# A change to a kernel

A Trainium2 kernel in Tile for eight cores. Each change is traced through the code before it is run; then its result is given, and at the end why.

## The inputs

From the reference program:

~~~python
D_MODEL = 2048
BATCH = 1
SEQ = 256
DEPTH = 1
GRID_W = 64
CTX_LEN = 256
N_MIXERS = 3
CHUNK = 64
EPS = 1e-6
GATE_CLIP = 30.0
FFN_HIDDEN = -(-8 * D_MODEL // (3 * 256)) * 256
HG_DK = 128
HG_HEADS = D_MODEL // HG_DK
HG_KEY_W = HG_HEADS * HG_DK
HG_DV = D_MODEL // HG_HEADS
HG_VAL_W = HG_HEADS * HG_DV
GLA_HEADS = 4
GLA_KEY_W = D_MODEL // 2
GLA_VAL_W = D_MODEL
GLA_DK = GLA_KEY_W // GLA_HEADS
GLA_DV = GLA_VAL_W // GLA_HEADS
GLA_GATE_RANK = 16
GLA_GATE_NORM = 16.0
DN_DK = 128
DN_DV = 128
DN_QK_HEADS = D_MODEL // 128
DN_V_HEADS = 2 * DN_QK_HEADS
DN_KEY_W = DN_QK_HEADS * DN_DK
DN_VAL_W = DN_V_HEADS * DN_DV
DN_QKV_W = 2 * DN_KEY_W + DN_VAL_W
CONV_K = 5
N_HG = (DEPTH + N_MIXERS - 1) // N_MIXERS
N_GLA = (DEPTH + N_MIXERS - 2) // N_MIXERS
N_DN = DEPTH // N_MIXERS
kernel_name = "hybrid_bidir_hgrn2_gla_deltanet_dit"
~~~

The reference program's inputs, by name, type and shape, before any split over the cores:

~~~text
x: bfloat16 [1, 256, 2048]
c: bfloat16 [1, 2048]
ctx: bfloat16 [1, 256, 2048]
c_ctx: bfloat16 [2048]
w_ada: bfloat16 [1, 2048, 12288]
b_ada: bfloat16 [1, 12288]
norm_mix: bfloat16 [1, 2048]
norm_ffn: bfloat16 [1, 2048]
hg_lb_logits: bfloat16 [1, 2048]
hg_w_in: bfloat16 [1, 2048, 6144]
hg_w_f: bfloat16 [1, 2, 2048, 2048]
hg_o_norm: bfloat16 [1, 128]
hg_w_o: bfloat16 [1, 2048, 2048]
gla_w_in: bfloat16 [0, 2048, 6144]
gla_w_g1: bfloat16 [0, 2, 2048, 16]
gla_w_g2: bfloat16 [0, 2, 16, 1024]
gla_b_g: bfloat16 [0, 2, 1024]
gla_o_norm: bfloat16 [0, 512]
gla_w_o: bfloat16 [0, 2048, 2048]
dn_w_in: bfloat16 [0, 2048, 12288]
dn_conv: bfloat16 [0, 5, 8192]
dn_w_b: bfloat16 [0, 2, 2048, 32]
dn_w_a: bfloat16 [0, 2, 2048, 32]
dn_a_log: bfloat16 [0, 2, 32]
dn_dt_bias: bfloat16 [0, 2, 32]
dn_o_norm: bfloat16 [0, 128]
dn_w_o: bfloat16 [0, 4096, 2048]
ffn_w_gate: bfloat16 [1, 2048, 5632]
ffn_w_up: bfloat16 [1, 2048, 5632]
ffn_w_down: bfloat16 [1, 5632, 2048]
final_norm: bfloat16 [2048]
~~~

## The kernel

This version passes the check below. Parts that the changes do not touch are left out, as marked.

~~~python
import numpy as np
import concourse.bass as bass
from concourse import mybir
from concourse.bass import ds
from contextlib import ExitStack
F32 = mybir.dt.float32
BF16 = mybir.dt.bfloat16
U8 = mybir.dt.uint8
ACT = mybir.ActivationFunctionType
ALU = mybir.AluOpType
ALL = ("core_a", "core_b", "hbm")
EPS = 1e-6
D = 2048
KT = 16
GROUPS = [list(range(8))]
PIECES = (256, 256, 192)
ROWB = 16
ROWF = 28
def input_shard_spec():
    return {
        "hg_w_f": (None, None, None, ALL),
        "hg_w_o": (None, None, ALL),
        "ffn_w_gate": (None, None, ALL),
        "ffn_w_up": (None, None, ALL),
        "ffn_w_down": (None, ALL, None),
    }
# ... lines 27 to 33 left out
def kernel(tc, ins, outs):
# ... lines 35 to 37 left out
    V, S, G, T, P = nc.vector, nc.scalar, nc.gpsimd, nc.tensor, nc.sync
    E = mybir.EngineType
    def col(g):
        return ds(pid * 256 + g * 2048, 256)
    masks_d = nc.inline_tensor(_masks(), name="lvl_masks")
    ident_d = nc.inline_tensor(np.eye(128, dtype=np.float32), name="ident32")
    def after(dma, op):
        tc.add_manual_dep(dma.ins, op.ins.name, mybir.DependencyInfo(mybir.DependencyClass.Sync, mybir.DependencyReason.DATA), reason="hold the load behind the exchange")
    with ExitStack() as es:
        pool = es.enter_context(tc.sbuf_pool(name="sb", bufs=1))
        ps = es.enter_context(tc.psum_pool(name="ps", bufs=1))
        def at(shape, dt, name, o):
            return pool.tile(shape, dt, name=name, tag=name, offset=o)
        def nbytes(shape, dt):
            n = mybir.dt.size(dt)
            for d in shape[1:]:
                n *= d
            return (n + 31) // 32 * 32
        class Region:
            def __init__(self, start, end):
                self.o, self.end = start, end
            def __call__(self, shape, dt, name):
                o = self.o
                self.o += nbytes(shape, dt)
                assert self.o <= self.end, (name, self.o, self.end)
                return at(shape, dt, name, o)
        def psb(shape, dt, name, tag):
            return ps.tile(shape, dt, name=name, tag=tag, bufs={"big": 4, "tp": 2, "sm": 2}[tag])
        K = 1024
        r1 = 0
        r2 = 41152
        r2end = r2 + 41 * K
# ... lines 70 to 73 left out
        new = Region(r6 + 8 * K, 191 * K)
# ... lines 75 to 80 left out
        r2b = R2.o
# ... lines 82 to 84 left out
        aTl = [R3([128, 4, 256], BF16, f"aTl{i}") for i in range(4)]
        R4 = Region(r4, r5)
        ada = [R4([128, KT, 256], BF16, f"ada{g}") for g in range(4)]
        junk = [at([128, D], BF16, f"junk{i}", r5 + i * 4 * K) for i in range(2)]
        wo = at([128, KT, 256], BF16, "wo", r6)
        vr1 = new([32, 128], BF16, "vr1")
        vr = new([30, 128], BF16, "vr")
        vc1 = new([128, 32], F32, "vc1")
        vc = new([128, 30], F32, "vc")
        sg2 = new([128, 32], F32, "sg2")
        s2 = new([128, KT, 2], BF16, "s2")
        ident32 = new([128, 128], F32, "ident32s")
        ident = new([128, 128], BF16, "ident")
        ones32 = new([128, 128], F32, "ones32")
        inv16 = new([128, 1], BF16, "inv16")
        lvl = new([128, 7, 128], U8, "lvl")
        scr = new([128, 1], F32, "scr")
        sjunk = new([128, 8], F32, "sjunk")
        scr2 = new([128, 1], F32, "scr2")
        mhalf = new([128, 2], F32, "mhalf")
        rows = new([128, 8], F32, "rows")
        modall = new([128, 8, 8], F32, "modall")
        modA = new([128, KT, 2], F32, "modA")
        modB = new([128, KT, 2], F32, "modB")
        ss = [new([128, 2], F32, f"ss{j}") for j in range(2)]
        xown = new([128, 2, 256], BF16, "xown")
        xT = new([128, 2, 256], BF16, "xT")
        onb = new([128, 128], BF16, "onb")
        fnb = new([128, 256], F32, "fnb")
        fnr = new([128, 256], BF16, "fnr")
        bcol = new([128, 8], F32, "bcol")
        A4 = new([128, 2], F32, "A4")
        dg5 = new([128, 2, 128], BF16, "dg5")
        hb = [new([128, 2, 128], BF16, f"hb{t}") for t in range(2)]
        man = es.enter_context(tc.manual_schedule(engines={E.PE, E.Activation, E.DVE, E.Pool, E.SP}))
        vc_ctx = ins["ctx"][0].rearrange("(j p) d -> j p d", p=128)
        xl = ins["x"][0].rearrange("(j p) d -> j p d", p=128)
        S.dma_start(out=vr1[0:16, :], in_=ins["c"][0, :].rearrange("(k p) -> k p", p=128))
        S.dma_start(out=vr1[16:32, :], in_=ins["c_ctx"][:].rearrange("(k p) -> k p", p=128))
        S.dma_start(out=ident32[:], in_=ident_d[:, :])
# ... lines 125 to 132 left out
        def load_wf(i):
            return [P.dma_start(out=wf[i][:, d], in_=ins["hg_w_f"][0, d, 512 * i:512 * i + 512, :].rearrange("(k p) c -> p k c", p=128)) for d in range(2)]
# ... lines 135 to 137 left out
        G.tensor_tensor(scr2[:], scr2[:], mhalf[:, 0:1], ALU.pow)
        G.dma_start(out=vr[0:16, :], in_=ins["norm_mix"][0, :].rearrange("(k p) -> k p", p=128))
        for t in range(2):
            G.dma_start(out=vr[ROWB + 6 * t:ROWB + 6 * t + 6, :], in_=ins["b_ada"][0].rearrange("(g r) -> g r", g=6)[:, ds(pid * 256 + t * 128, 128)])
        G.dma_start(out=vr[ROWF:ROWF + 2, :], in_=ins["norm_ffn"][0, col(0)].rearrange("(t p) -> t p", p=128))
        V.memset(ones32[:], 1.0)
        V.memset(inv16[:], 1.0 / D)
        def rsqrt(t):
            G.tensor_tensor(t, t, mhalf[0:t.shape[0], 0:t.shape[1]], ALU.pow)
        def sum8(dst, src):
            n = dst.shape[0]
            V.tensor_tensor_reduce(sjunk[0:n], src, ones32[0:n, 0:8], 1.0, EPS, ALU.mult, ALU.add, dst)
            rsqrt(dst)
        def columns(dst, src, n):
            p_ = psb([128, n], BF16, "pcol", "tp")
            T.transpose(p_[:], src[:], ident[0:n, 0:n])
            V.tensor_copy(dst[:], p_[:])
        def norm(i):
            V.tensor_tensor_reduce(junk[1][:], xr[2 * i][:], xr[2 * i][:], 1.0 / D, EPS, ALU.mult, ALU.add, ss[i][:, 0:1])
# ... lines 157 to 174 left out
        def ctx_tile(i):
            pt = psb([128, 4, 256], BF16, "pt", "tp" if i < 2 else "big")
            transposes(i, 0, pt)
            if i % 2 == 0:
                V.tensor_copy(aTc[i][:], pt[:])
            else:
                S.copy(aTc[i][:], pt[:])
# ... lines 182 to 187 left out
        prc = [psb([128, 2, 2], F32, f"prc{ct}", "sm") for ct in range(2)]
        def prow(g):
            for i in range(2):
                for ct in range(2):
                    for k in range(8 * i, 8 * i + 8):
                        T.matmul(prc[ct][:, g, :], lhsT=ada01[g][i][:, k % 8, ct * 128:(ct + 1) * 128], rhs=s2[:, k, :], start=(k == 0), stop=(k == KT - 1))
        bias = vc[:, ROWB:ROWB + 12].rearrange("p (t g) -> p g t", g=6)
        prow(0)
        for i in range(3):
            ctx_tile(i)
        columns(vc, vr, 30)
        prow(1)
        rv = rows[:].rearrange("p (g t w) -> p g t w", g=2, t=2)
        for ct in range(2):
            last = V.tensor_tensor(rv[:, :, ct], prc[ct][:], bias[:, 0:2, ct].unsqueeze(2).to_broadcast([128, 2, 2]), ALU.add)
        ctx_tile(3)
        with tc.collective(replica_groups=GROUPS, shared_outs=[modall[:]], sems=1) as cc:
            (recv,) = cc.sems
            n = cc.remote_dma_broadcast_einops(modall[:], rows[:], remote_sem=recv, repeat="R p f -> S p R f")
            cc.wait_inc(recv, n, acquire=[modall[:]])
        after(load_wf(1)[1], last)
        load_wf(2)
# ... lines 210 to 213 left out
        P.dma_start(out=wq[:], in_=wi[:, :, col(0)])
        P.dma_start(out=wvg[:, :, 0:256], in_=wi[:, :, col(1)])
        P.dma_start(out=wvg[:, :, 256:512], in_=wi[:, :, col(2)])
        P.dma_start(out=xown[:], in_=ins["x"][0].rearrange("(j p) d -> p j d", p=128)[:, :, col(0)])
        P.dma_start(out=lvl[:], in_=masks_d[:, :, :])
        P.dma_start(out=onb[:], in_=ins["hg_o_norm"][0:1, :].to_broadcast([128, 128]))
        P.dma_start(out=fnr[:], in_=ins["final_norm"][col(0)].unsqueeze(0).to_broadcast([128, 256]))
        for j in range(3):
            P.dma_start(out=ada[j][:], in_=wa[:, :, col(2 + j)])
        P.dma_start(out=wo[:], in_=ins["hg_w_o"][0].rearrange("(k p) c -> p k c", p=128))
        P.dma_start(out=ada[3][:], in_=wa[:, :, col(5)])
        mv = modall[:].rearrange("p r (g t w) -> p r g t w", g=2, t=2)
# ... lines 226 to 228 left out
        V.scalar_tensor_tensor(mA, mv[:, :, 1], 1.0, nmv, ALU.add, ALU.mult)
        def modulate(dst, src, k, w, dve):
            a, b = modA[:, k, w:w + 1], modB[:, k, w:w + 1]
            if dve:
# ... lines 233 to 235 left out
        B = Region(r2, r2end)
# ... lines 237 to 240 left out
        pz = [psb([128, 512], F32, f"pz{i}", "big") for i in range(4)]
        def zmm(k, hd, lat):
            hh, d = hd // 2, hd % 2
            a = (aTl if lat else aTc)[k // 4][:, k % 4, :]
            T.matmul(pz[hd][:, lat * 256:lat * 256 + 256], lhsT=wf[k // 4][:, d, k % 4, hh * 128:(hh + 1) * 128], rhs=a, start=(k == 0), stop=(k == KT - 1))
# ... lines 246 to 287 left out
        B = Region(r2b, r2end)
# ... lines 289 to 291 left out
        gs = B([128, 2, 256], F32, "gs")
# ... lines 293 to 296 left out
        X = [B([128, 2, 256], BF16, f"X{h}") for h in range(2)]
        Y = [B([128, 2, 256], BF16, f"Y{h}") for h in range(2)]
        ks = [B([128, 256], BF16, f"ks{h}") for h in range(2)]
        Ad = [B([128, 2, 128], BF16, f"Ad{h}") for h in range(2)]
        Ao = [B([128, 2, 128], BF16, f"Ao{h}") for h in range(2)]
        tots = [[B([128, 2, 256 >> l], F32, f"tot{h}{l}") for l in range(1, 8)] for h in range(2)]
        ss4 = [B([128, 2], F32, f"ss4{h}") for h in range(2)]
        sqo = B([128, 128], BF16, "sqo")
        og = [B([128, 2, 128], BF16, f"og{j}") for j in range(2)]
        oT = [B([128, 256], BF16, f"oT{j}") for j in range(2)]
        V.memset(zer[:], 0.0)
        def decay(hd):
# ... lines 309 to 319 left out
        def total(h, l):
            tl = tot(h, l - 1).rearrange("p a (b w) -> p a b w", w=2)
            (V if l < 4 else G).tensor_tensor(tot(h, l), tl[:, :, :, 0], tl[:, :, :, 1], ALU.mult)
        pq = {}
        def qmm(hh, k0, k1):
            if k0 == 0:
                pq[hh] = psb([128, 256], F32, "pq", "sm")
            for k in range(k0, k1):
                T.matmul(pq[hh][:], lhsT=wq[:, k, hh * 128:(hh + 1) * 128], rhs=aTl[k // 4][:, k % 4, :], start=(k == 0), stop=(k == KT - 1))
            if k1 == KT:
                S.activation(qs[:, hh, :], pq[hh][:], ACT.Sigmoid)
                V.scalar_tensor_tensor(q[:, hh, :], pq[hh][:], 128.0 ** -0.5, qs[:, hh, :], ALU.mult, ALU.mult)
        qmm(0, 0, KT)
        def tree_init(h):
            fl, kl = f[:, 2 * h:2 * h + 2, 256:512], kk_[:, 2 * h:2 * h + 2, 256:512]
            S.copy(X[h][:, 1, :], kl[:, 1, :])
            S.copy(Y[h][:, 0, :], kl[:, 0, :])
            V.tensor_tensor(X[h][:, 0, :], q[:, h, :], fl[:, 0, :], ALU.mult)
            V.tensor_tensor(Y[h][:, 1, :], q[:, h, :], fl[:, 1, :], ALU.mult)
            V.tensor_tensor(ks[h][:], kl[:, 0, :], kl[:, 1, :], ALU.add)
            total(h, 1)
        def tree_diag(h):
            pd = psb([128, 2, 128], F32, "pl", "tp")
            for j in range(2):
                sl = slice(j * 128, (j + 1) * 128)
                T.matmul(pd[:, j, :], lhsT=ks[h][:, sl], rhs=q[:, h, sl], start=True, stop=True)
            V.tensor_tensor(Ad[h][:], pd[:], ident[:].unsqueeze(1).to_broadcast([128, 2, 128]), ALU.mult)
        def tree_level(h, l):
            H = 1 << l
# ... lines 349 to 385 left out
        po = {}
        def o_raw(h):
            e = slice(h * 128, (h + 1) * 128)
            p_ = po[h] = psb([128, 2, 128], F32, f"po{h}", "sm")
            for j in range(2):
                sl = slice(j * 128, (j + 1) * 128)
                T.matmul(p_[:, j, :], lhsT=X[h][:, 0, sl], rhs=st[:, 2 * h, :], start=True, stop=False)
                T.matmul(p_[:, j, :], lhsT=Y[h][:, 1, sl], rhs=st[:, 2 * h + 1, :], start=False, stop=False)
                T.matmul(p_[:, j, :], lhsT=Ad[h][:, j, :], rhs=vt[:, 2 + j, e], start=False, stop=False)
                T.matmul(p_[:, j, :], lhsT=Ao[h][:, 1 - j, :], rhs=vt[:, 3 - j, e], start=False, stop=True)
            for j in range(2):
                S.activation(sqo[:], p_[:, j, :], ACT.Square, scale=128.0 ** -0.5, accum_out=ss4[h][:, j:j + 1])
            V.tensor_scalar(ss4[h][:], ss4[h][:], EPS, None, ALU.add)
            rsqrt(ss4[h][:])
        def o_gate(j):
            for h in range(2):
                V.scalar_tensor_tensor(og[j][:, h, :], po[h][:, j, :], ss4[h][:, j:j + 1], gs[:, j, h * 128:(h + 1) * 128], ALU.mult, ALU.mult)
        def o_out(j):
            pot = psb([128, 2, 128], BF16, "pot", "tp")
            for h in range(2):
                T.transpose(pot[:, h, :], og[j][:, h, :], ident[:])
            return S.copy(oT[j][:], pot[:].rearrange("p h t -> p (h t)"))
        tree_init(0)
        stream = [(0.53, lambda k=k: qmm(1, k, k + 4)) for k in range(0, KT, 4)]
        stream += [(0.53, lambda k=k: [zmm(kk, 2 + d, 1) for kk in (k, k + 1) for d in range(2)]) for k in range(0, KT, 2)]
        stream.append((0, lambda: head1_start()))
        def vmm(p_, a, j, cs, k0, k1):
            for k in range(k0, k1):
                T.matmul(p_, lhsT=a[k // 4][:, k % 4, j * 128:(j + 1) * 128], rhs=wvg[:, k, cs], start=(k == 0), stop=(k == KT - 1))
        def projection(a, jj, cs, tag, done):
            hold = {}
            def piece(k0):
                if k0 == 0:
                    hold["p"] = psb([128, 256], F32, "pv", tag)
                vmm(hold["p"][:], a, jj, cs, k0, k0 + 4)
                if k0 == 12:
                    done(hold["p"])
            for k0 in range(0, KT, 4):
                stream.append((0.53, lambda k0=k0: piece(k0)))
        for j in range(2):
            projection(aTc, j, slice(0, 256), "sm", lambda p_, j=j: S.copy(vt[:, j, :], p_[:]))
        stream.append((0.5, lambda: states()))
        sgg = qs
        def g_done(p_, j):
            S.activation(sgg[:, j, :], p_[:], ACT.Sigmoid)
            V.tensor_tensor(gs[:, j, :], p_[:], sgg[:, j, :], ALU.mult)
            g3 = gs[:, j, :].rearrange("p (h e) -> p h e", h=2)
            V.tensor_tensor(g3, g3, onb[:].unsqueeze(1).to_broadcast([128, 2, 128]), ALU.mult)
        for j in range(2):
            projection(aTl, j, slice(0, 256), "big", lambda p_, j=j: S.copy(vt[:, 2 + j, :], p_[:]))
        projection(aTl, 0, slice(256, 512), "big", lambda p_: g_done(p_, 0))
        pbc = {}
        def bcmm(g, ct):
            if (g, ct) == (0, 0):
                pbc[0] = pbc[1] = pbc[2] = psb([128, 8], F32, "pbc", "big")
            if (g, ct) == (3, 0):
                pbc[3] = psb([128, 8], F32, "pb5", "sm")
            i = g * 2 + ct
            for k in range(KT):
                T.matmul(pbc[g][:, i:i + 1], lhsT=ada[g][:, k, ct * 128:(ct + 1) * 128], rhs=s2[:, k, 0:1], start=(k == 0), stop=(k == KT - 1))
            if (g, ct) == (2, 1):
                V.tensor_tensor(bcol[:, 0:6].rearrange("p (g t) -> p g t", t=2), pbc[0][:, 0:6].rearrange("p (g t) -> p g t", t=2), bias[:, 2:5], ALU.add)
                V.scalar_tensor_tensor(A4[:], bcol[:, 4:6], 1.0, vc[:, ROWF:ROWF + 2], ALU.add, ALU.mult)
# ... lines 449 to 454 left out
        events = [(1.6, 0, lambda: tree_diag(0), 0.13), (7.0, 0, states_t, 0.5)]
# ... lines 456 to 462 left out
        events.sort(key=lambda e: e[0])
        clock = [0.0]
        def head1_start():
            gates(1, 1)
            b = clock[0]
            events.extend([(b + 1.7, 1, lambda: tree_init(1), 0), (b + 2.8, 1, lambda: tree_diag(1), 0.13)])
            for l in range(8):
                events.append((b + 3.3 + 1.3 * l, 1, lambda l=l: tree_level(1, l), 0.25))
            events.sort(key=lambda e: e[0])
        def pop():
            e = events.pop(0)
            e[2]()
            clock[0] += e[3]
        def head_done(h):
            while any(e[1] == h for e in events):
                pop()
            o_raw(h)
        def run():
            for dur, fn in stream:
                while events and events[0][0] <= clock[0]:
                    pop()
                fn()
                clock[0] += dur
            stream.clear()
        run()
        head_done(0)
        head_done(1)
        projection(aTl, 1, slice(256, 512), "big", lambda p_: g_done(p_, 1))
        gup = [[at([128, KT, w], BF16, f"gu{i}{u}", r5 + 32 * sum(PIECES[:i]) * 2 + u * 32 * w)[:] for u in range(2)] for i, w in enumerate(PIECES[:2])]
        gu2 = at([128, KT, 2 * PIECES[2]], BF16, "gu2", r5 + 32 * 1024)
        gup.append([gu2[:, :, 0:128], gu2[:, :, 256:384]])
        def load_gu(i):
            c0 = sum(PIECES[:i])
            r = []
            for u, n in enumerate(("ffn_w_gate", "ffn_w_up")):
                src = ins[n][0].rearrange("(k p) c -> p k c", p=128)[:, :, c0:c0 + PIECES[i]]
                if i == 2:
                    if u == 0:
                        r.append(P.dma_start(out=gu2[:, :, 0:192], in_=src))
                    else:
                        r.append(P.dma_start(out=gu2[:, :, 192:256], in_=src[:, :, 128:192]))
                        r.append(P.dma_start(out=gu2[:, :, 256:384], in_=src[:, :, 0:128]))
                    continue
                for hf in range(2):
                    r.append(P.dma_start(out=gup[i][u][:, 8 * hf:8 * hf + 8], in_=src[:, 8 * hf:8 * hf + 8]))
            return r
        wd = [at([128, 6, 512], BF16, f"wd{c}", 16576 + c * 6144) for c in range(4)]
        def load_wd(c):
            sl = slice(c * 512, c * 512 + 512)
            return [P.dma_start(out=wd[c][:, 0:5, :], in_=ins["ffn_w_down"][0, 0:640, sl].rearrange("(k p) c -> p k c", p=128)),
                    P.dma_start(out=wd[c][0:64, 5, :], in_=ins["ffn_w_down"][0, 640:704, sl])]
        lg = load_gu(0)
        oall = [at([128, 8, 256], BF16, f"oall{h}", r1 + h * 4 * K) for h in range(2)]
        hallf = [at([128, 8, 131], F32, f"hall{t}", r1 + 8 * K + t * 4192) for t in range(2)]
        hall = [hallf[t][:].bitcast(BF16) for t in range(2)]
        B = Region(r2, r2 + 16 * K)
        payf = [B([128, 131], F32, f"pay{t}") for t in range(2)]
        sqh = [B([128, 2, 128], BF16, f"sqh{t}") for t in range(2)]
        with tc.collective(replica_groups=GROUPS, shared_outs=[oall[0][:], oall[1][:], hallf[0][:], hallf[1][:]], sems=4) as cc:
            sems = list(cc.sems)
            def keep_warm(n):
                pw = psb([128, 512], F32, "pw", "tp")
                for i in range(n):
                    T.matmul(pw[:], lhsT=ident[:], rhs=xT[:].rearrange("p c t -> p (c t)"), start=True, stop=True)
            def send_o(j):
                last = o_out(j)
                n = cc.remote_dma_broadcast_einops(oall[j][:], oT[j][:], remote_sem=sems[j], repeat="R p f -> S p R f")
                cc.wait_inc(sems[j], n, acquire=[oall[j][:]])
                if j == 1:
                    after(lg[2], last)
            o_gate(0)
            run()
            send_o(0)
            o_gate(1)
            keep_warm(2)
            send_o(1)
            while events:
                pop()
            keep_warm(2)
            bcmm(2, 0)
            bcmm(2, 1)
            V.memset(payf[0][:], 0.0)
            V.memset(payf[1][:], 0.0)
            pay = [payf[t][:].bitcast(BF16)[:, 0:260].rearrange("p (c x) -> p c x", c=2) for t in range(2)]
            V.tensor_copy(pay[0][:, :, 128:129], bcol[:, 2:4].unsqueeze(2))
            py = [[psb([128, 128], F32, f"py{t}{ct}", "big") for ct in range(2)] for t in range(2)]
            def ymm(t, ct):
                for i in range(KT):
                    T.matmul(py[t][ct][:], lhsT=wo[:, i, ct * 128:(ct + 1) * 128], rhs=oall[t][:, i // 2, (i % 2) * 128:(i % 2) * 128 + 128], start=(i == 0), stop=(i == KT - 1))
            def h_chain(t):
                for ct in range(2):
                    V.scalar_tensor_tensor(hb[t][:, ct, :], py[t][ct][:], bcol[:, ct:ct + 1], xT[:, ct, t * 128:(t + 1) * 128], ALU.mult, ALU.add)
                    S.activation(sqh[t][:, ct, :], hb[t][:, ct, :], ACT.Square)
                for ct in range(2):
                    V.tensor_scalar(pay[t][:, ct, 0:128], hb[t][:, ct, :], A4[:, ct:ct + 1], None, ALU.mult)
            def h_send(t):
                pss = psb([128, 1], F32, "pss", "sm")
                for ct in range(2):
                    T.matmul(pss[:], lhsT=sqh[t][:, ct, :], rhs=inv16[:], start=(ct == 0), stop=(ct == 1))
                op = V.tensor_copy(payf[t][:, 130:131], pss[:])
                n = cc.remote_dma_broadcast_einops(hallf[t][:], payf[t][:], remote_sem=sems[2 + t], repeat="R p f -> S p R f")
                cc.wait_inc(sems[2 + t], n, acquire=[hallf[t][:]])
                return op
            ymm(0, 0)
            ymm(0, 1)
            h_chain(0)
            ymm(1, 0)
            h_send(0)
            ymm(1, 1)
            h_chain(1)
            bcmm(3, 0)
            bcmm(3, 1)
            keep_warm(1)
            last = h_send(1)
            keep_warm(2)
        for q_ in load_gu(1):
            after(q_, last)
        load_gu(2)
        for c in range(4):
            G.memset(wd[c][64:128, 5, :], 0.0)
            load_wd(c)
        V.tensor_tensor(bcol[:, 6:8], pbc[3][:, 6:8], bias[:, 5], ALU.add)
        for ct in range(2):
            V.tensor_scalar(dg5[:, ct, :], ident32[:], bcol[:, 6 + ct:7 + ct], None, ALU.mult)
        sst = [B([128, 1], F32, f"sst{t}") for t in range(2)]
        dg = B([128, 2, 128], F32, "dg")
        R = B([128, 2, 128], F32, "R")
        def scale_row(t):
            sum8(sst[t][:], hallf[t][:, :, 130])
            V.tensor_scalar(dg[:, t, :], ident32[:], sst[t][:], None, ALU.mult)
        def scale_row2(t):
            pR = psb([128, 128], F32, "pR", "sm")
            T.matmul(pR[:], lhsT=ones32[:], rhs=dg[:, t, :], start=True, stop=True)
            S.copy(R[:, t, :], pR[:])
        F = Region(r2b, r2end)
        act = F([128, 6, 256], BF16, "act")
        gr = [F([128, 2, 128], F32, f"gr{i}") for i in range(2)]
        ur = [F([128, 2, 128], F32, f"ur{i}") for i in range(2)]
        sg = [F([128, 2, 128], F32, f"sg{i}") for i in range(2)]
        bb = [F([128, 2], F32, f"bb{i}") for i in range(2)]
        pgu = {}
        V.memset(act[64:128, 5, :], 0.0)
        V.tensor_copy(fnb[:], fnr[:])
        def gumm(m, u, t):
            if t == 0:
                pgu[m, u] = psb([128, 2, 130], F32, f"pgu{u}", "big")
            n = 129 if t == 0 else 128
            for k in range(KT):
                o_ = (k % 2) * 130
                w = gu2[:, k, 128:256] if m == 5 else gup[m // 2][u][:, k, (m % 2) * 128:(m % 2) * 128 + 128]
                T.matmul(pgu[m, u][:, t, 0:n], lhsT=w, rhs=hall[t][:, k // 2, o_:o_ + n], start=(k == 0), stop=(k == KT - 1))
        def gupost(m, ts=(0, 1)):
            M = 128 if m < 5 else 64
            b = m % 2
            g_, u_ = (pgu[m, 0][0:M], pgu[m, 1][0:M]) if m < 5 else (pgu[m, 0][0:64], pgu[m, 0][64:128])
            t0, t1 = ts[0], ts[-1] + 1
            if t0 == 0:
                V.tensor_copy(bb[b][0:M, 0:1], g_[:, 0, 128:129])
                V.tensor_copy(bb[b][0:M, 1:2], u_[:, 0, 128:129])
            g__, u__, s__ = gr[b][0:M, t0:t1], ur[b][0:M, t0:t1], sg[b][0:M, t0:t1]
            V.tensor_tensor(g__, g_[:, t0:t1, 0:128], R[0:M, t0:t1], ALU.mult)
            S.activation(s__, g__, ACT.Sigmoid, bias=bb[b][0:M, 0:1])
            V.tensor_tensor(u__, u_[:, t0:t1, 0:128], R[0:M, t0:t1], ALU.mult)
            V.scalar_tensor_tensor(g__, g__, bb[b][0:M, 0:1], s__, ALU.add, ALU.mult)
            V.scalar_tensor_tensor(act[0:M, m, t0 * 128:t1 * 128].rearrange("p (t x) -> p t x", x=128), u__, bb[b][0:M, 1:2], g__, ALU.add, ALU.mult)
        scale_row(0)
        for m in range(2):
            for u in range(2):
                gumm(m, u, 0)
        scale_row2(0)
        scale_row(1)
        gumm(0, 0, 1)
        gumm(0, 1, 1)
        scale_row2(1)
        gupost(0)
        gumm(1, 0, 1)
        gumm(1, 1, 1)
        gupost(1)
        for m in (2, 3, 5, 4):
            for u in range(1 if m == 5 else 2):
                gumm(m, u, 0)
                gumm(m, u, 1)
            if m == 4:
                gupost(m, (0,))
                gupost(m, (1,))
            else:
                gupost(m)
        TP = ((0, 128), (128, 64), (192, 64))
        got = [at([128, 8, 2 * n], BF16, f"got{i}", r3 + o * K) for i, ((_, n), o) in enumerate(zip(TP, (0, 4, 6)))]
        fallf = [at([n, 8, 130], F32, f"fall{i}", o) for i, ((_, n), o) in enumerate(zip(TP, (r3 + 8 * K, r4, r4 + 5 * K)))]
        fall = [t_[:].bitcast(BF16) for t_ in fallf]
        res = [at([n, 8, 256], BF16, f"res{i}", r4 + (10 + 4 * i) * K) for i, (_, n) in enumerate(TP)]
        finf = [F([n, 130], F32, f"fin{i}") for i, (_, n) in enumerate(TP)]
        sf = [F([n, 1], F32, f"sf{i}") for i, (_, n) in enumerate(TP)]
        part = [F([128, 8, 2, n], BF16, f"part{i}") for i, (_, n) in enumerate(TP)]
        junk2 = F([128, 256], BF16, "junk2")
        for t_ in finf:
            V.memset(t_[:], 0.0)
        MS = (0, 1, 2, 3, 5, 4)
        def dmm(p_, t, c, i, m):
            o, n = TP[t]
            T.matmul(p_, lhsT=wd[c][:, m, i * 128:(i + 1) * 128], rhs=act[:, m, o:o + n], start=(m == MS[0]), stop=(m == MS[-1]))
        def down(t, c):
            n = TP[t][1]
            pdn = psb([128, 4, n], F32, "pdn", "big")
            for i in range(4):
                for m in MS:
                    dmm(pdn[:, i, :], t, c, i, m)
            o_ = part[t][:, 2 * c:2 * c + 2].rearrange("p s i x -> p (s i) x")
            (S.copy if c % 2 == 0 else V.tensor_copy)(o_, pdn[:])
        def down_first(t, c):
            n = TP[t][1]
            pd = [psb([128, n], F32, "pdn", tag) for tag in ("sm", "tp", "sm", "tp")]
            for i in range(4):
                for m in MS[:-1]:
                    dmm(pd[i][:], t, c, i, m)
            for i in range(4):
                dmm(pd[i][:], t, c, i, MS[-1])
                (S.copy if i % 2 == 0 else V.tensor_copy)(part[t][:, 2 * c + i // 2, i % 2, :], pd[i][:])
        with tc.collective(replica_groups=GROUPS, shared_outs=[t_[:] for t_ in got + fallf], sems=6) as cc:
            sems = list(cc.sems)
            def reduce_send(t):
                n = cc.remote_dma_broadcast_einops(got[t][:], part[t][:].rearrange("p s i x -> p s (i x)"), remote_sem=sems[t], rearrange="R p S f -> S p R f")
                cc.wait_inc(sems[t], n, acquire=[got[t][:]])
            def reduce_sum(t):
                o, n = TP[t]
                pr = psb([n, 2, 128], F32, "pr", "sm")
                for ct in range(2):
                    T.matmul(pr[:, ct, :], lhsT=hb[o // 128][:, ct, o % 128:o % 128 + n], rhs=ident[:], start=True, stop=False)
                    for r in range(8):
                        T.matmul(pr[:, ct, :], lhsT=got[t][:, r, ct * n:(ct + 1) * n], rhs=dg5[:, ct, :], start=False, stop=(r == 7))
                p_ = pr[:].rearrange("p c x -> p (c x)")
                S.activation(junk2[0:n], p_, ACT.Square, scale=D ** -0.5, accum_out=finf[t][:, 128:129])
                V.tensor_tensor(finf[t][:].bitcast(BF16)[:, 0:256], p_, fnb[0:n], ALU.mult)
                n_ = cc.remote_dma_broadcast_einops(fallf[t][:], finf[t][:], remote_sem=sems[3 + t], repeat="R p f -> S p R f")
                cc.wait_inc(sems[3 + t], n_, acquire=[fallf[t][:]])
            def final(t):
                o, n = TP[t]
                sum8(sf[t][:], fallf[t][:, :, 128])
                for hf in range(2):
                    sl = slice(4 * hf, 4 * hf + 4)
                    V.tensor_scalar(res[t][:, sl], fall[t][:, sl, 0:256], sf[t][:], None, ALU.mult)
                    (S if t == 2 and hf == 1 else P).dma_start(out=out[0, o:o + n, hf * 1024:hf * 1024 + 1024], in_=res[t][:, sl].rearrange("p r c -> p (r c)"))
            down_first(0, 0)
            for c in range(1, 4):
                down(0, c)
# ... lines 709 to 711 left out
            reduce_send(1)
            reduce_sum(0)
            for c in range(4):
                down(2, c)
            reduce_send(2)
            final(0)
            reduce_sum(1)
            reduce_sum(2)
            final(1)
            final(2)
~~~

## The check

Each version is built for the chip and then run in the instruction-level simulator with its race detector on. The run must end, and the outputs must be finite and agree with the reference within bounds. A version can fail by a data race, a semaphore race, a deadlock, NaN or inf, wrong values, a read of memory that it has not written, or a refusal by the build. The simulator fills memory that was never written with NaN and refuses most reads of bytes that still belong to an earlier tile. Tile gives a tile its slot at its first write; tiles of one tag take their slots in the order in which the code first writes them, while other ready work may be reordered; a deadlock over slots is found when the kernel is built. The race detector takes semaphore waits and drains, with what follows from them, as order. Queue order serves between TensorE's matmuls and transposes, except in the row-tile case below; on another engine it does not order a compute instruction's write after an earlier compute instruction's read, whatever the distance. It also counts as data races, when nothing orders them, two engines on one PSUM bank and 32-partition quadrant, reads included; two matmuls from different row tiles of one tiling mode into one bank and quadrant; and two Pool instructions in which different Q7 cores both read or both write the same 16 partitions, the cores being counted from each operand's start partition. A wait on an engine's compute instruction covers its earlier compute instructions. Most reads of SBUF or PSUM bytes last written under another tensor's name are refused, padding included.

## Change 1, to the kernel above

~~~diff
--- before.py
+++ after.py
@@ -16,6 +16,7 @@
 PIECES = (256, 256, 192)
 ROWB = 16
 ROWF = 28
+ROWO = 30
 def input_shard_spec():
     return {
         "hg_w_f": (None, None, None, ALL),
@@ -88,9 +89,9 @@
         junk = [at([128, D], BF16, f"junk{i}", r5 + i * 4 * K) for i in range(2)]
         wo = at([128, KT, 256], BF16, "wo", r6)
         vr1 = new([32, 128], BF16, "vr1")
-        vr = new([30, 128], BF16, "vr")
+        vr = new([31, 128], BF16, "vr")
         vc1 = new([128, 32], F32, "vc1")
-        vc = new([128, 30], F32, "vc")
+        vc = new([128, 31], F32, "vc")
         sg2 = new([128, 32], F32, "sg2")
         s2 = new([128, KT, 2], BF16, "s2")
         ident32 = new([128, 128], F32, "ident32s")
@@ -99,7 +100,7 @@
         inv16 = new([128, 1], BF16, "inv16")
         lvl = new([128, 7, 128], U8, "lvl")
         scr = new([128, 1], F32, "scr")
-        sjunk = new([128, 8], F32, "sjunk")
+        sjunk = new([128, 16], F32, "sjunk")
         scr2 = new([128, 1], F32, "scr2")
         mhalf = new([128, 2], F32, "mhalf")
         rows = new([128, 8], F32, "rows")
@@ -109,7 +110,6 @@
         ss = [new([128, 2], F32, f"ss{j}") for j in range(2)]
         xown = new([128, 2, 256], BF16, "xown")
         xT = new([128, 2, 256], BF16, "xT")
-        onb = new([128, 128], BF16, "onb")
         fnb = new([128, 256], F32, "fnb")
         fnr = new([128, 256], BF16, "fnr")
         bcol = new([128, 8], F32, "bcol")
@@ -139,14 +139,18 @@
         G.dma_start(out=vr[0:16, :], in_=ins["norm_mix"][0, :].rearrange("(k p) -> k p", p=128))
         for t in range(2):
             G.dma_start(out=vr[ROWB + 6 * t:ROWB + 6 * t + 6, :], in_=ins["b_ada"][0].rearrange("(g r) -> g r", g=6)[:, ds(pid * 256 + t * 128, 128)])
+        G.dma_start(out=vr[ROWO:ROWO + 1, :], in_=ins["hg_o_norm"][0:1, :])
         G.dma_start(out=vr[ROWF:ROWF + 2, :], in_=ins["norm_ffn"][0, col(0)].rearrange("(t p) -> t p", p=128))
         V.memset(ones32[:], 1.0)
         V.memset(inv16[:], 1.0 / D)
         def rsqrt(t):
             G.tensor_tensor(t, t, mhalf[0:t.shape[0], 0:t.shape[1]], ALU.pow)
         def sum8(dst, src):
-            n = dst.shape[0]
-            V.tensor_tensor_reduce(sjunk[0:n], src, ones32[0:n, 0:8], 1.0, EPS, ALU.mult, ALU.add, dst)
+            n, w = dst.shape[0], 8 * (src.shape[2] if len(src.shape) == 3 else 1)
+            o_, j_ = ones32[0:n, 0:w], sjunk[0:n, 0:w]
+            if len(src.shape) == 3:
+                o_, j_ = (a.rearrange("p (r c) -> p r c", r=8) for a in (o_, j_))
+            V.tensor_tensor_reduce(j_, src, o_, 1.0, EPS, ALU.mult, ALU.add, dst)
             rsqrt(dst)
         def columns(dst, src, n):
             p_ = psb([128, n], BF16, "pcol", "tp")
@@ -195,7 +199,7 @@
         prow(0)
         for i in range(3):
             ctx_tile(i)
-        columns(vc, vr, 30)
+        columns(vc, vr, 31)
         prow(1)
         rv = rows[:].rearrange("p (g t w) -> p g t w", g=2, t=2)
         for ct in range(2):
@@ -216,7 +220,6 @@
         P.dma_start(out=wvg[:, :, 256:512], in_=wi[:, :, col(2)])
         P.dma_start(out=xown[:], in_=ins["x"][0].rearrange("(j p) d -> p j d", p=128)[:, :, col(0)])
         P.dma_start(out=lvl[:], in_=masks_d[:, :, :])
-        P.dma_start(out=onb[:], in_=ins["hg_o_norm"][0:1, :].to_broadcast([128, 128]))
         P.dma_start(out=fnr[:], in_=ins["final_norm"][col(0)].unsqueeze(0).to_broadcast([128, 256]))
         for j in range(3):
             P.dma_start(out=ada[j][:], in_=wa[:, :, col(2 + j)])
@@ -300,7 +303,7 @@
         Ad = [B([128, 2, 128], BF16, f"Ad{h}") for h in range(2)]
         Ao = [B([128, 2, 128], BF16, f"Ao{h}") for h in range(2)]
         tots = [[B([128, 2, 256 >> l], F32, f"tot{h}{l}") for l in range(1, 8)] for h in range(2)]
-        ss4 = [B([128, 2], F32, f"ss4{h}") for h in range(2)]
+        ss4 = B([128, 2, 2], F32, "ss4")
         sqo = B([128, 128], BF16, "sqo")
         og = [B([128, 2, 128], BF16, f"og{j}") for j in range(2)]
         oT = [B([128, 256], BF16, f"oT{j}") for j in range(2)]
@@ -394,17 +397,18 @@
                 T.matmul(p_[:, j, :], lhsT=Ad[h][:, j, :], rhs=vt[:, 2 + j, e], start=False, stop=False)
                 T.matmul(p_[:, j, :], lhsT=Ao[h][:, 1 - j, :], rhs=vt[:, 3 - j, e], start=False, stop=True)
             for j in range(2):
-                S.activation(sqo[:], p_[:, j, :], ACT.Square, scale=128.0 ** -0.5, accum_out=ss4[h][:, j:j + 1])
-            V.tensor_scalar(ss4[h][:], ss4[h][:], EPS, None, ALU.add)
-            rsqrt(ss4[h][:])
+                S.activation(sqo[:], p_[:, j, :], ACT.Square, scale=128.0 ** -0.5, accum_out=ss4[:, j, h:h + 1])
+                if h == 1:
+                    V.tensor_scalar(ss4[:, j, :], ss4[:, j, :], EPS, None, ALU.add)
+                    rsqrt(ss4[:, j, :])
         def o_gate(j):
             for h in range(2):
-                V.scalar_tensor_tensor(og[j][:, h, :], po[h][:, j, :], ss4[h][:, j:j + 1], gs[:, j, h * 128:(h + 1) * 128], ALU.mult, ALU.mult)
+                V.scalar_tensor_tensor(og[j][:, h, :], po[h][:, j, :], ss4[:, j, h:h + 1], gs[:, j, h * 128:(h + 1) * 128], ALU.mult, ALU.mult)
         def o_out(j):
             pot = psb([128, 2, 128], BF16, "pot", "tp")
             for h in range(2):
                 T.transpose(pot[:, h, :], og[j][:, h, :], ident[:])
-            return S.copy(oT[j][:], pot[:].rearrange("p h t -> p (h t)"))
+            return S.activation(oT[j][:], pot[:].rearrange("p h t -> p (h t)"), ACT.Copy, scale=vc[:, ROWO:ROWO + 1])
         tree_init(0)
         stream = [(0.53, lambda k=k: qmm(1, k, k + 4)) for k in range(0, KT, 4)]
         stream += [(0.53, lambda k=k: [zmm(kk, 2 + d, 1) for kk in (k, k + 1) for d in range(2)]) for k in range(0, KT, 2)]
@@ -429,10 +433,9 @@
         def g_done(p_, j):
             S.activation(sgg[:, j, :], p_[:], ACT.Sigmoid)
             V.tensor_tensor(gs[:, j, :], p_[:], sgg[:, j, :], ALU.mult)
-            g3 = gs[:, j, :].rearrange("p (h e) -> p h e", h=2)
-            V.tensor_tensor(g3, g3, onb[:].unsqueeze(1).to_broadcast([128, 2, 128]), ALU.mult)
         for j in range(2):
             projection(aTl, j, slice(0, 256), "big", lambda p_, j=j: S.copy(vt[:, 2 + j, :], p_[:]))
+        stream.append((0, lambda: head_done(0)))
         projection(aTl, 0, slice(256, 512), "big", lambda p_: g_done(p_, 0))
         pbc = {}
         def bcmm(g, ct):
@@ -468,6 +471,7 @@
             events.extend([(b + 1.7, 1, lambda: tree_init(1), 0), (b + 2.8, 1, lambda: tree_diag(1), 0.13)])
             for l in range(8):
                 events.append((b + 3.3 + 1.3 * l, 1, lambda l=l: tree_level(1, l), 0.25))
+            clock.append(b + 3.3 + 1.3 * 8)
             events.sort(key=lambda e: e[0])
         def pop():
             e = events.pop(0)
@@ -476,7 +480,10 @@
         def head_done(h):
             while any(e[1] == h for e in events):
                 pop()
-            o_raw(h)
+            if h == 0:
+                o_raw(0)
+                events.append((clock[1], 1, lambda: o_raw(1), 0.5))
+                events.sort(key=lambda e: e[0])
         def run():
             for dur, fn in stream:
                 while events and events[0][0] <= clock[0]:
@@ -485,7 +492,6 @@
                 clock[0] += dur
             stream.clear()
         run()
-        head_done(0)
         head_done(1)
         projection(aTl, 1, slice(256, 512), "big", lambda p_: g_done(p_, 1))
         gup = [[at([128, KT, w], BF16, f"gu{i}{u}", r5 + 32 * sum(PIECES[:i]) * 2 + u * 32 * w)[:] for u in range(2)] for i, w in enumerate(PIECES[:2])]
@@ -511,25 +517,24 @@
             sl = slice(c * 512, c * 512 + 512)
             return [P.dma_start(out=wd[c][:, 0:5, :], in_=ins["ffn_w_down"][0, 0:640, sl].rearrange("(k p) c -> p k c", p=128)),
                     P.dma_start(out=wd[c][0:64, 5, :], in_=ins["ffn_w_down"][0, 640:704, sl])]
-        lg = load_gu(0)
+        load_gu(0)
+        load_gu(1)
         oall = [at([128, 8, 256], BF16, f"oall{h}", r1 + h * 4 * K) for h in range(2)]
-        hallf = [at([128, 8, 131], F32, f"hall{t}", r1 + 8 * K + t * 4192) for t in range(2)]
-        hall = [hallf[t][:].bitcast(BF16) for t in range(2)]
+        hallf = [at([128, 8, w], F32, f"hall{i}", r1 + 8 * K + o) for i, (w, o) in enumerate(((65, 0), (66, 2080), (131, 4192)))]
+        hall = [t_[:].bitcast(BF16) for t_ in hallf]
         B = Region(r2, r2 + 16 * K)
-        payf = [B([128, 131], F32, f"pay{t}") for t in range(2)]
+        payf = [B([128, w], F32, f"pay{i}") for i, w in enumerate((65, 66, 131))]
         sqh = [B([128, 2, 128], BF16, f"sqh{t}") for t in range(2)]
-        with tc.collective(replica_groups=GROUPS, shared_outs=[oall[0][:], oall[1][:], hallf[0][:], hallf[1][:]], sems=4) as cc:
+        with tc.collective(replica_groups=GROUPS, shared_outs=[t_[:] for t_ in oall + hallf], sems=5) as cc:
             sems = list(cc.sems)
             def keep_warm(n):
                 pw = psb([128, 512], F32, "pw", "tp")
                 for i in range(n):
                     T.matmul(pw[:], lhsT=ident[:], rhs=xT[:].rearrange("p c t -> p (c t)"), start=True, stop=True)
             def send_o(j):
-                last = o_out(j)
+                o_out(j)
                 n = cc.remote_dma_broadcast_einops(oall[j][:], oT[j][:], remote_sem=sems[j], repeat="R p f -> S p R f")
                 cc.wait_inc(sems[j], n, acquire=[oall[j][:]])
-                if j == 1:
-                    after(lg[2], last)
             o_gate(0)
             run()
             send_o(0)
@@ -541,103 +546,108 @@
             keep_warm(2)
             bcmm(2, 0)
             bcmm(2, 1)
-            V.memset(payf[0][:], 0.0)
-            V.memset(payf[1][:], 0.0)
-            pay = [payf[t][:].bitcast(BF16)[:, 0:260].rearrange("p (c x) -> p c x", c=2) for t in range(2)]
-            V.tensor_copy(pay[0][:, :, 128:129], bcol[:, 2:4].unsqueeze(2))
+            for t_ in payf:
+                V.memset(t_[:], 0.0)
+            payb = [t_[:].bitcast(BF16) for t_ in payf]
+            pay = [[payb[0], payb[1]], [payb[2], payb[2][:, 130:260]]]
+            for ct in range(2):
+                V.tensor_copy(pay[0][ct][:, 128:129], bcol[:, 2 + ct:3 + ct])
             py = [[psb([128, 128], F32, f"py{t}{ct}", "big") for ct in range(2)] for t in range(2)]
             def ymm(t, ct):
                 for i in range(KT):
                     T.matmul(py[t][ct][:], lhsT=wo[:, i, ct * 128:(ct + 1) * 128], rhs=oall[t][:, i // 2, (i % 2) * 128:(i % 2) * 128 + 128], start=(i == 0), stop=(i == KT - 1))
-            def h_chain(t):
-                for ct in range(2):
-                    V.scalar_tensor_tensor(hb[t][:, ct, :], py[t][ct][:], bcol[:, ct:ct + 1], xT[:, ct, t * 128:(t + 1) * 128], ALU.mult, ALU.add)
-                    S.activation(sqh[t][:, ct, :], hb[t][:, ct, :], ACT.Square)
-                for ct in range(2):
-                    V.tensor_scalar(pay[t][:, ct, 0:128], hb[t][:, ct, :], A4[:, ct:ct + 1], None, ALU.mult)
-            def h_send(t):
+            def h_chain(t, ct):
+                V.scalar_tensor_tensor(hb[t][:, ct, :], py[t][ct][:], bcol[:, ct:ct + 1], xT[:, ct, t * 128:(t + 1) * 128], ALU.mult, ALU.add)
+                S.activation(sqh[t][:, ct, :], hb[t][:, ct, :], ACT.Square)
+                V.tensor_scalar(pay[t][ct][:, 0:128], hb[t][:, ct, :], A4[:, ct:ct + 1], None, ALU.mult)
+            def h_sumsq(t, dst):
                 pss = psb([128, 1], F32, "pss", "sm")
                 for ct in range(2):
                     T.matmul(pss[:], lhsT=sqh[t][:, ct, :], rhs=inv16[:], start=(ct == 0), stop=(ct == 1))
-                op = V.tensor_copy(payf[t][:, 130:131], pss[:])
-                n = cc.remote_dma_broadcast_einops(hallf[t][:], payf[t][:], remote_sem=sems[2 + t], repeat="R p f -> S p R f")
-                cc.wait_inc(sems[2 + t], n, acquire=[hallf[t][:]])
-                return op
+                return V.tensor_copy(dst, pss[:])
+            def h_send(i):
+                n = cc.remote_dma_broadcast_einops(hallf[i][:], payf[i][:], remote_sem=sems[2 + i], repeat="R p f -> S p R f")
+                cc.wait_inc(sems[2 + i], n, acquire=[hallf[i][:]])
             ymm(0, 0)
+            h_chain(0, 0)
+            h_send(0)
             ymm(0, 1)
-            h_chain(0)
+            h_chain(0, 1)
             ymm(1, 0)
-            h_send(0)
+            h_sumsq(0, payf[1][:, 65:66])
+            h_send(1)
+            h_chain(1, 0)
             ymm(1, 1)
-            h_chain(1)
+            h_chain(1, 1)
             bcmm(3, 0)
             bcmm(3, 1)
-            keep_warm(1)
-            last = h_send(1)
-            keep_warm(2)
-        for q_ in load_gu(1):
+            sst = [B([128, 1], F32, f"sst{t}") for t in range(2)]
+            dg = B([128, 2, 128], F32, "dg")
+            R = B([128, 2, 128], F32, "R")
+            def scale_row(t):
+                sum8(sst[t][:], hallf[1 + t][:, :, 65 + 65 * t])
+                V.tensor_scalar(dg[:, t, :], ident32[:], sst[t][:], None, ALU.mult)
+            def scale_row2(t):
+                pR = psb([128, 128], F32, "pR", "sm")
+                T.matmul(pR[:], lhsT=ones32[:], rhs=dg[:, t, :], start=True, stop=True)
+                S.copy(R[:, t, :], pR[:])
+            F = Region(r2b, r2end)
+            act = F([128, 6, 256], BF16, "act")
+            gr = [F([128, 2, 128], F32, f"gr{i}") for i in range(2)]
+            ur = [F([128, 2, 128], F32, f"ur{i}") for i in range(2)]
+            sg = [F([128, 2, 128], F32, f"sg{i}") for i in range(2)]
+            bb = [F([128, 2], F32, f"bb{i}") for i in range(2)]
+            pgu = {}
+            def gumm(m, u, t, cts=(0, 1)):
+                if t == 0 and cts[0] == 0:
+                    pgu[m, u] = psb([128, 2, 130], F32, f"pgu{u}", "big")
+                n = 129 if t == 0 else 128
+                for k in [2 * r + ct for ct in cts for r in range(8)]:
+                    a = hall[k % 2][:, k // 2, 0:n] if t == 0 else hall[2][:, k // 2, (k % 2) * 130:(k % 2) * 130 + n]
+                    w = gu2[:, k, 128:256] if m == 5 else gup[m // 2][u][:, k, (m % 2) * 128:(m % 2) * 128 + 128]
+                    T.matmul(pgu[m, u][:, t, 0:n], lhsT=w, rhs=a, start=(k == 0), stop=(k == KT - 1))
+            def gupost(m, ts=(0, 1)):
+                M = 128 if m < 5 else 64
+                b = m % 2
+                g_, u_ = (pgu[m, 0][0:M], pgu[m, 1][0:M]) if m < 5 else (pgu[m, 0][0:64], pgu[m, 0][64:128])
+                t0, t1 = ts[0], ts[-1] + 1
+                if t0 == 0:
+                    V.tensor_copy(bb[b][0:M, 0:1], g_[:, 0, 128:129])
+                    V.tensor_copy(bb[b][0:M, 1:2], u_[:, 0, 128:129])
+                g__, u__, s__ = gr[b][0:M, t0:t1], ur[b][0:M, t0:t1], sg[b][0:M, t0:t1]
+                V.tensor_tensor(g__, g_[:, t0:t1, 0:128], R[0:M, t0:t1], ALU.mult)
+                S.activation(s__, g__, ACT.Sigmoid, bias=bb[b][0:M, 0:1])
+                V.tensor_tensor(u__, u_[:, t0:t1, 0:128], R[0:M, t0:t1], ALU.mult)
+                V.scalar_tensor_tensor(g__, g__, bb[b][0:M, 0:1], s__, ALU.add, ALU.mult)
+                V.scalar_tensor_tensor(act[0:M, m, t0 * 128:t1 * 128].rearrange("p (t x) -> p t x", x=128), u__, bb[b][0:M, 1:2], g__, ALU.add, ALU.mult)
+            for m in range(2):
+                for u in range(2):
+                    gumm(m, u, 0, (0,))
+            last = h_sumsq(1, payf[2][:, 130:131])
+            h_send(2)
+            scale_row(0)
+            for m in range(2):
+                for u in range(2):
+                    gumm(m, u, 0, (1,))
+            scale_row(1)
+        for q_ in load_gu(2):
             after(q_, last)
-        load_gu(2)
+        scale_row2(0)
+        gumm(0, 0, 1)
+        gumm(0, 1, 1)
+        scale_row2(1)
         for c in range(4):
             G.memset(wd[c][64:128, 5, :], 0.0)
             load_wd(c)
-        V.tensor_tensor(bcol[:, 6:8], pbc[3][:, 6:8], bias[:, 5], ALU.add)
-        for ct in range(2):
-            V.tensor_scalar(dg5[:, ct, :], ident32[:], bcol[:, 6 + ct:7 + ct], None, ALU.mult)
-        sst = [B([128, 1], F32, f"sst{t}") for t in range(2)]
-        dg = B([128, 2, 128], F32, "dg")
-        R = B([128, 2, 128], F32, "R")
-        def scale_row(t):
-            sum8(sst[t][:], hallf[t][:, :, 130])
-            V.tensor_scalar(dg[:, t, :], ident32[:], sst[t][:], None, ALU.mult)
-        def scale_row2(t):
-            pR = psb([128, 128], F32, "pR", "sm")
-            T.matmul(pR[:], lhsT=ones32[:], rhs=dg[:, t, :], start=True, stop=True)
-            S.copy(R[:, t, :], pR[:])
-        F = Region(r2b, r2end)
-        act = F([128, 6, 256], BF16, "act")
-        gr = [F([128, 2, 128], F32, f"gr{i}") for i in range(2)]
-        ur = [F([128, 2, 128], F32, f"ur{i}") for i in range(2)]
-        sg = [F([128, 2, 128], F32, f"sg{i}") for i in range(2)]
-        bb = [F([128, 2], F32, f"bb{i}") for i in range(2)]
-        pgu = {}
-        V.memset(act[64:128, 5, :], 0.0)
-        V.tensor_copy(fnb[:], fnr[:])
-        def gumm(m, u, t):
-            if t == 0:
-                pgu[m, u] = psb([128, 2, 130], F32, f"pgu{u}", "big")
-            n = 129 if t == 0 else 128
-            for k in range(KT):
-                o_ = (k % 2) * 130
-                w = gu2[:, k, 128:256] if m == 5 else gup[m // 2][u][:, k, (m % 2) * 128:(m % 2) * 128 + 128]
-                T.matmul(pgu[m, u][:, t, 0:n], lhsT=w, rhs=hall[t][:, k // 2, o_:o_ + n], start=(k == 0), stop=(k == KT - 1))
-        def gupost(m, ts=(0, 1)):
-            M = 128 if m < 5 else 64
-            b = m % 2
-            g_, u_ = (pgu[m, 0][0:M], pgu[m, 1][0:M]) if m < 5 else (pgu[m, 0][0:64], pgu[m, 0][64:128])
-            t0, t1 = ts[0], ts[-1] + 1
-            if t0 == 0:
-                V.tensor_copy(bb[b][0:M, 0:1], g_[:, 0, 128:129])
-                V.tensor_copy(bb[b][0:M, 1:2], u_[:, 0, 128:129])
-            g__, u__, s__ = gr[b][0:M, t0:t1], ur[b][0:M, t0:t1], sg[b][0:M, t0:t1]
-            V.tensor_tensor(g__, g_[:, t0:t1, 0:128], R[0:M, t0:t1], ALU.mult)
-            S.activation(s__, g__, ACT.Sigmoid, bias=bb[b][0:M, 0:1])
-            V.tensor_tensor(u__, u_[:, t0:t1, 0:128], R[0:M, t0:t1], ALU.mult)
-            V.scalar_tensor_tensor(g__, g__, bb[b][0:M, 0:1], s__, ALU.add, ALU.mult)
-            V.scalar_tensor_tensor(act[0:M, m, t0 * 128:t1 * 128].rearrange("p (t x) -> p t x", x=128), u__, bb[b][0:M, 1:2], g__, ALU.add, ALU.mult)
-        scale_row(0)
-        for m in range(2):
-            for u in range(2):
-                gumm(m, u, 0)
-        scale_row2(0)
-        scale_row(1)
-        gumm(0, 0, 1)
-        gumm(0, 1, 1)
-        scale_row2(1)
         gupost(0)
         gumm(1, 0, 1)
         gumm(1, 1, 1)
         gupost(1)
+        V.tensor_tensor(bcol[:, 6:8], pbc[3][:, 6:8], bias[:, 5], ALU.add)
+        for ct in range(2):
+            V.tensor_scalar(dg5[:, ct, :], ident32[:], bcol[:, 6 + ct:7 + ct], None, ALU.mult)
+        V.memset(act[64:128, 5, :], 0.0)
+        V.tensor_copy(fnb[:], fnr[:])
         for m in (2, 3, 5, 4):
             for u in range(1 if m == 5 else 2):
                 gumm(m, u, 0)
@@ -686,23 +696,27 @@
                 cc.wait_inc(sems[t], n, acquire=[got[t][:]])
             def reduce_sum(t):
                 o, n = TP[t]
-                pr = psb([n, 2, 128], F32, "pr", "sm")
+                pr = [psb([n, 128], F32, f"pr{ct}", "sm" if t != 1 else "tp") for ct in range(2)]
                 for ct in range(2):
-                    T.matmul(pr[:, ct, :], lhsT=hb[o // 128][:, ct, o % 128:o % 128 + n], rhs=ident[:], start=True, stop=False)
+                    T.matmul(pr[ct][:], lhsT=hb[o // 128][:, ct, o % 128:o % 128 + n], rhs=ident[:], start=True, stop=False)
                     for r in range(8):
-                        T.matmul(pr[:, ct, :], lhsT=got[t][:, r, ct * n:(ct + 1) * n], rhs=dg5[:, ct, :], start=False, stop=(r == 7))
-                p_ = pr[:].rearrange("p c x -> p (c x)")
-                S.activation(junk2[0:n], p_, ACT.Square, scale=D ** -0.5, accum_out=finf[t][:, 128:129])
-                V.tensor_tensor(finf[t][:].bitcast(BF16)[:, 0:256], p_, fnb[0:n], ALU.mult)
+                        T.matmul(pr[ct][:], lhsT=got[t][:, r, ct * n:(ct + 1) * n], rhs=dg5[:, ct, :], start=False, stop=(r == 7))
+                fb = finf[t][:].bitcast(BF16)
+                for ct in range(2):
+                    sl = slice(ct * 128, ct * 128 + 128)
+                    S.activation(junk2[0:n, sl], pr[ct][:], ACT.Square, scale=D ** -0.5, accum_out=finf[t][:, 128 + ct:129 + ct])
+                    op = V.tensor_tensor(fb[:, sl], pr[ct][:], fnb[0:n, sl], ALU.mult)
                 n_ = cc.remote_dma_broadcast_einops(fallf[t][:], finf[t][:], remote_sem=sems[3 + t], repeat="R p f -> S p R f")
                 cc.wait_inc(sems[3 + t], n_, acquire=[fallf[t][:]])
-            def final(t):
+                return op
+            def final_scale(t):
+                sum8(sf[t][:], fallf[t][:, :, 128:130])
+            def final_mul(t, c=6):
+                V.tensor_scalar(res[t][:, 0:c], fall[t][:, 0:c, 0:256], sf[t][:], None, ALU.mult)
+                S.activation(res[t][:, c:8], fall[t][:, c:8, 0:256], ACT.Copy, scale=sf[t][:])
+            def store(t, a, b, eng):
                 o, n = TP[t]
-                sum8(sf[t][:], fallf[t][:, :, 128])
-                for hf in range(2):
-                    sl = slice(4 * hf, 4 * hf + 4)
-                    V.tensor_scalar(res[t][:, sl], fall[t][:, sl, 0:256], sf[t][:], None, ALU.mult)
-                    (S if t == 2 and hf == 1 else P).dma_start(out=out[0, o:o + n, hf * 1024:hf * 1024 + 1024], in_=res[t][:, sl].rearrange("p r c -> p (r c)"))
+                return eng.dma_start(out=out[0, o:o + n, a * 256:b * 256], in_=res[t][:, a:b].rearrange("p r c -> p (r c)"))
             down_first(0, 0)
             for c in range(1, 4):
                 down(0, c)
@@ -714,8 +728,15 @@
             for c in range(4):
                 down(2, c)
             reduce_send(2)
-            final(0)
+            final_scale(0)
             reduce_sum(1)
-            reduce_sum(2)
-            final(1)
-            final(2)
+            final_mul(0)
+            last = reduce_sum(2)
+            after(store(0, 0, 8, P), last)
+            final_scale(1)
+            final_mul(1)
+            store(1, 0, 8, P)
+            final_scale(2)
+            final_mul(2)
+            store(2, 0, 6, P)
+            store(2, 6, 8, S)
~~~

### Trace

1. The diff, in order.
 - `ROWO = 30`; `vr` goes from 30 to 31 rows, `vc` from 30 to 31 columns, `sjunk` from 8 to 16 columns; `onb` and its load are removed.
 - A Pool-queue DMA fills `vr[30:31]`; `sum8` gains a 3-D form; `columns(vc, vr, 31)`.
 - The two `ss4` tiles become one `[128, 2, 2]`; `o_out` scales by `vc[:, 30:31]`; the `onb` product leaves `g_done`.
 - `head_done(0)` enters the stream; `o_raw(1)` becomes an event at `clock[1]`.
 - `load_gu(0)` and `load_gu(1)` lose their holds, `load_gu(2)` gains one.
 - `hallf`/`payf` become three tiles of widths 65, 66, 131; 5 semaphores; `h_chain`/`h_send` are split.
 - `gumm` gains `cts`; eight partial passes and both `scale_row` calls move into the collective. The `pbc[3]` read moves after `gupost(1)`.
 - `reduce_sum` uses two banks under "sm" or "tp"; `final` is split over V and S; the stores change.

2. Row 30 of `vr`. The other writers cover 0..15, 16..27 and 28..29, so row 30 has one writer, before `columns`. Does the odd count hurt? The Trainium skill (PSUM) says a 2-byte transpose writes pairs, and an odd count zeroes the half-word after the last element. Here that is element 31, inside the tile's padded bank; `V.tensor_copy` reads 0..30. No wrong byte is read.

3. Is the norm on the right axis? `pot[:, h, :]` is the transpose of `og[j][:, h, :]` (tokens by e), so its partitions are e. `vc[:, 30]` holds `hg_o_norm[e]`, and both heads share it. The factor commutes with the row scale and the gate, so the product is the same. The scale is a `[128, 1]` F32 pointer in SBUF, which ACTIVATE takes.

4. `ss4`. `o_raw(0)` writes `[:, 0, 0]` and `[:, 1, 0]`; `o_raw(1)` writes `[:, j, 1]`, then adds EPS and runs pow over `[:, j, :]`, shape `[128, 2]`, matching `mhalf`. Each value gets EPS once. This needs `o_raw(0)` first.

5. The event order. `head1_start` precedes the projections in the stream and appends `clock[1] = b + 13.7`. `head_done(0)` comes after the four value projections, so `clock[1]` exists and `vt[:, 2 + j]` is written. It pops until no head-0 event is left, calls `o_raw(0)`, then queues `o_raw(1)`. The last `tree_level(1, 7)` is at b + 3.3 + 9.1 = b + 12.4, earlier than b + 13.7. `head_done(1)` pops the rest, so `po[1]` exists before `o_gate(0)`. The bodies of `states`, `tree_level` and lines 449 to 454 and 456 to 462 are left out; `states()` itself stands before `head_done(0)` in the stream.

6. Early loads. `gup[1]` lies at r5 + 16384 to r5 + 32768. Does a later reader, such as the last `projection` on `wvg` inside `run()`, own those bytes? The address of `wvg` is in a left-out line. The printed tiles read later lie elsewhere: `aTl` in R3, `ada` in r4..r5, `wo` at r6, `oall` in r1. `junk` at r5 is 8 KiB, under `gup[0]`. The removed `after` calls only hold loads, as their reason string says. No printed line conflicts; this stays open in a small degree.

7. `hallf` sizes: 8·65·4 = 2080, 8·66·4 = 2112, 8·131·4 = 4192. Offsets 0, 2080, 4192; the end is 8192 + 8384 = 16576, where `wd[0]` starts. No overlap. `payf[1][:, 65]` is bf16 130..131, past the 129 used columns; `payf[2][:, 130]` is past 260. All three are zeroed first. `scale_row` reads column 65 of `hallf[1]` and column 130 of `hallf[2]`: the right ones.

8. Semaphores: `sems[0..1]` serve `oall`, and `sems[2 + i]` for i = 0, 1, 2 are 2, 3, 4, of 5. Each has one send and one wait. Could cores block each other? Every core sends part 0 and part 1 before PE reads `hall[0]`; part 2 needs only PE work that waits on part 0. No cycle.

9. `gumm` partial passes. For `(0,)` k runs 0, 2, .., 14, start at 0, no stop; for `(1,)` 1, 3, .., 15, stop at 15. Four groups are open at once, in four "big" tiles of their own banks, so no `first_mm` clears another's bits. `pss` between them is an "sm" bank. The t = 1 group of a bank starts after its t = 0 group has ended. The default pass also begins at 0 and ends at 15. The four tiles need the `py` slots; `h_chain(1, 1)`, the last reader of `py`, is written before.

10. "sm" has two slots. Order: pss(0), pb5, pss(1), pR(0), pR(1). pb5 now lives until `V.tensor_tensor(bcol[:, 6:8], pbc[3]...)`, which follows `gupost(1)`, and `gupost(0)` needs R from both pR. Does pR(0) wait on pb5? Only if slots go in strict rotation; Tile takes them from a free pool. pss(1) ends at its `V.tensor_copy`, before `scale_row(0)`; pR(0) takes that slot, and pR(1) follows after `S.copy(R[:, 0])`. One slot suffices. A strict rotation would deadlock here, so this is the narrowest place.

11. The B region: 288 + 288 + 544 + 2·512 + 2·32 + 2·1024 = 4256 bytes, under 16 KiB. The `new` region shrinks: 256 bytes of `onb` go, 32 bytes come for `sjunk`, and `vc` stays at 128.

12. `load_gu(2)` held on `last`, a V copy already issued in the collective: no cycle. `gu2` is first read at m = 5. `act[64:128, 5]` is zeroed before `gupost(5)`, which writes rows 0..63. `dg5` and `fnb` are written before `reduce_sum`.

13. `reduce_sum`: `pr[ct]` has its own bank. t = 0 and 2 use both "sm" slots, t = 1 both "tp"; they are freed by the S and V reads. `down_first` used both tags earlier and is drained by its copies. The skill warns of two engines on one bank and quadrant; Tile serializes S and V on one tensor's bank. `finf` columns 128 and 129 take the two sums, inside width 130.

14. `sum8` in 3-D: src `[n, 8, 2]`, ones and junk 16 wide viewed as `[n, 8, 2]`; EPS is the seed once, and the sum covers both halves. `final_mul` splits `res` 0..5 on V, 6..7 on S, with a `[n, 1]` F32 scale. The stores cover 0..8, 0..8, 0..6 and 6..8: all columns.

15. `after(store(0, ...), last)`: `last` is V's product in `reduce_sum(2)`, written earlier, and it does not depend on the store. V waits on fall 0 in `final_scale(0)` before `reduce_sum(1)`; every core has sent fall 0 by then. No cycle.

16. Weighing. No printed line gives a certain fault. The riskiest new access is pR(0)'s first write while pb5 is held; it closes on the `V.tensor_copy(dst, pss[:])` that frees the other "sm" slot. Next is the unheld `load_gu(1)`, whose old owners are partly unseen. The forecast is a pass, with a slot deadlock as the leading alternative.

Verdict before the run: it passes the check (chance of passing: 70 in 100).

### Result

The version passed the check.

## Why change 1 passed

A near version read memory that it had not written, or went out of bounds:

~~~text
concourse.bass_interp.WorkerFailure: Worker process crashed during simulation: 1 (exit code 1), 2 (exit code 1), 3 (exit code 1), 4 (exit code 1), 5 (exit code 1), 6 (exit code 1), 7 (exit code 1), 8 (exit code 1)
Worker 1 raised RuntimeError: Attempt to read data for sbuf tensor ss4_586 (id: 101) accessed memory that's partially uninitialized
(The other workers' errors are in this exception's `raised`, and on stderr.)
~~~

From that version to this one:

~~~diff
--- before.py
+++ after.py
@@ -472,5 +472,5 @@
             for l in range(8):
                 events.append((b + 3.3 + 1.3 * l, 1, lambda l=l: tree_level(1, l), 0.25))
-            events.append((b + 3.3 + 1.3 * 8, 1, lambda: o_raw(1), 0.5))
+            clock.append(b + 3.3 + 1.3 * 8)
             events.sort(key=lambda e: e[0])
         def pop():
@@ -483,4 +483,6 @@
             if h == 0:
                 o_raw(0)
+                events.append((clock[1], 1, lambda: o_raw(1), 0.5))
+                events.sort(key=lambda e: e[0])
         def run():
             for dur, fn in stream:
~~~

The place that could most easily break is the shared `ss4`. `o_raw(1)` runs `V.tensor_scalar(ss4[:, j, :], ss4[:, j, :], EPS, None, ALU.add)` over both heads' columns, so `ss4[:, j, 0]` must already hold head 0's sum, written only by `o_raw(0)` through `accum_out=ss4[:, j, h:h + 1]`.

In the near version `head1_start` queued `o_raw(1)` at `b + 3.3 + 1.3 * 8` straight away. `run()` pops an event once `clock[0]` has reached its time, so `o_raw(1)` could be issued before `o_raw(0)`. The message, partially uninitialized data in `ss4_586`, fits that: column 1 written, column 0 not. It names the tensor only, but `o_gate` reads one column at a time and the pow follows the add, so that add is the read that can meet a half-written pair.

Here `head1_start` only stores the time by `clock.append(...)`. `head_done` calls `o_raw(0)` first and then `events.append((clock[1], 1, lambda: o_raw(1), 0.5))`, so no timing of the stream can put head 1 first. `head_done(1)` pops the event if `run()` has not. The rule comes from the message and the stated check: the bytes that this add reads must be written before they are read. Tile, for its part, tracks dependencies in the order in which the code issues the instructions.

On a chip. No chip run of this version is shown, and a pass in the simulator leaves that open.

The trace in hindsight. The forecast was right. Steps 4 and 5 decided it: step 4 states "This needs `o_raw(0)` first", and step 5 closes it with the queueing inside `head_done(0)`.

Step 11 holds: the payloads are 260, 264 and 524 bytes, padded to 288, 288 and 544, `sqh` takes 2·512, the `sst` tiles 2·32, `dg` and `R` 2·1024, and the sum is 4256. `vc` stays at 128 because 31·4 = 124 pads to 128, as 30·4 = 120 did.

Step 16 ranks the "sm" slots above the `ss4` order, which the near run shows to be the riskier. The pass settles the slot doubt. Step 6 rested on left-out addresses; the simulator found no fault there.

To carry over. When per-head tiles are merged and one head's code then operates on both heads' columns, check that the other head's writer is issued first on every path of the event queue, and not merely at a later nominal time.
